# A change to a kernel

A Trainium2 kernel in raw Bass. Each change is traced through the code before it is run; then its result is given, and at the end why.

## The inputs

From the reference program:

~~~python
D_MODEL = 1024
BATCH = 1
SEQ = 256
DEPTH = 1
N_MEM = 256
NORM_EPS = 1e-6
NEG_INF = -1e30
MIX_WIDTH = D_MODEL
MOBA_WIDTH = MIX_WIDTH // 2
RET_WIDTH = MIX_WIDTH - MOBA_WIDTH
MOBA_HEAD_DIM = 64
MOBA_HEADS = MOBA_WIDTH // MOBA_HEAD_DIM
MOBA_BLOCK = 256
MOBA_TOPK = 3
MOBA_Q_BLOCK = 32
ROPE_THETA = 500000.0
ROPE_DIM = MOBA_HEAD_DIM // 4
RET_HEADS = 4
RET_V_DIM = RET_WIDTH // RET_HEADS
RET_QK_DIM = RET_V_DIM // 2
RET_CHUNK = 128
RET_THETA = 10000.0
CROSS_HEADS = 4
CROSS_HEAD_DIM = D_MODEL // CROSS_HEADS
D_FF = -(-8 * D_MODEL // (3 * 256)) * 256
W_MQ = MOBA_WIDTH
W_MK = MOBA_WIDTH
W_MV = MOBA_WIDTH
W_RQ = RET_HEADS * RET_QK_DIM
W_RK = RET_HEADS * RET_QK_DIM
W_RV = RET_WIDTH
W_RG = RET_WIDTH
IN_PROJ_WIDTH = W_MQ + W_MK + W_MV + W_RQ + W_RK + W_RV + W_RG
DEPTH_2 = 2
Q_BLOCK = 128
D_FF_2 = 4 * D_MODEL
N_EVEN = (DEPTH_2 + 1) // 2
N_ODD = DEPTH_2 // 2
A_HEADS = 8
A_HEAD_DIM = 64
A_WIDTH = A_HEADS * A_HEAD_DIM
A_ROT_DIM = A_HEAD_DIM // 4
def setup_inputs(seed=0):
    out = dict(first_inputs(seed))
    for name, value in second_inputs(seed + 1).items():
        if name != "x":
            out[name + "_2"] = value
    return out
def setup_inputs(seed=0):
    import zlib
    import numpy as np
    out = dict(_drawn_inputs(seed))
    spreads = {}
    factors = {'norm_mix_pre_2': 2.751,
     'norm_mix_post_2': 4.777,
     'norm_ffn_pre_2': 4.437,
     'norm_ffn_post_2': 4.962,
     'odd_q_norm_2': 8.0,
     'odd_kv_norm_2': 6.608}
    for name, (base, spread) in spreads.items():
        noise = np.random.default_rng([zlib.crc32(name.encode()), seed]).standard_normal(out[name].shape)
        drawn = base * np.exp(spread * noise) if base else spread * noise
        out[name] = __import__('jax').numpy.asarray(drawn.astype(out[name].dtype))
    for name, factor in factors.items():
        out[name] = (out[name] * factor).astype(out[name].dtype)
    return out
~~~

## The kernel

This version passes the check below. Parts that the changes do not touch are left out, as marked.

~~~python
from contextlib import ExitStack
import concourse.bass as bass
import numpy as np
from concourse import mybir
F32 = mybir.dt.float32
F32R = mybir.dt.float32r
I32 = mybir.dt.int32
ALU = mybir.AluOpType
ACT = mybir.ActivationFunctionType
AX = mybir.AxisListType.X
P = 128
SEQ, D = 256, 1024
TT = SEQ // P
KC = D // P
# ... lines 15 to 23 left out
RING = 4
RAW = 2
# ... lines 26 to 32 left out
SIZES, FIRST = [], {}
# ... lines 34 to 39 left out
def block_kernel(nc, A, out, stop=99):
    with ExitStack() as ctx:
        def sb(name, shape, dt=F32):
            return ctx.enter_context(nc.sbuf_tensor(name, shape, dt))
        def sem(name):
            return ctx.enter_context(nc.semaphore(name))
# ... lines 46 to 50 left out
        hT_hi = sb("hT_hi", [P, KC, SEQ], F32R)
        hT_lo = sb("hT_lo", [P, KC, SEQ], F32R)
        gT_hi = sb("gT_hi", [P, KC, SEQ], F32R)
        gT_lo = sb("gT_lo", [P, KC, SEQ], F32R)
        gain = sb("gain", [P, GAIN_SLOTS, D])
        arena = sb("arena", [P, 12288])
        work = sb("work", [P, 6, 512])
# ... lines 58 to 68 left out
        PS = ctx.enter_context(nc.psum_tensor("PS", [P, 8, 512], F32))
# ... lines 70 to 72 left out
        def region(at, *shape):
            n = int(np.prod(shape))
            v = arena[:, at:at + n]
            if len(shape) == 2:
                return v.rearrange("p (a b) -> p a b", b=shape[1])
            if len(shape) == 3:
                return v.rearrange("p (a b c) -> p a b c", b=shape[1], c=shape[2])
            return v
        def acc(t, width=None):
            v = PS[:, 2 * t:2 * t + 2, :]
            return v if width is None else v[:, :, 0:width]
# ... lines 84 to 95 left out
        acc_half = sem("acc_half")
        acc_copied = sem("acc_copied")
        tb_ready = sem("tb_ready")
        tb_high = sem("tb_high")
        tb_free = [sem(f"tb_free{i}") for i in range(4)]
        ss_ready = sem("ss_ready")
        rstd_ready = sem("rstd_ready")
        h_ready = sem("h_ready")
        x_ready = sem("x_ready")
        dve_step = sem("dve_step")
# ... lines 106 to 108 left out
        class Steps:
            def __init__(self, eng, s):
                self.eng, self.s, self.n = eng, s, 0
            def mark(self, ins):
                self.n += 1
                ins.then_inc(self.s, 1)
            def wait(self):
                self.eng.wait_ge(self.s, self.n)
            def link(self, ins):
                self.mark(ins)
                self.wait()
        def out_banks(a, t):
            return PS[:, t, :] if a.H * a.dv == 512 else acc(t).rearrange("p a b -> p (a b)")
        class Attention:
            def __init__(self, name, heads, dv, scale, causal_blocks, q, k, v):
# ... lines 124 to 127 left out
                width = self.cols[1][1]
# ... lines 129 to 135 left out
                self.turned = sem(name + "_turned")
                self.copied = sem(name + "_copied")
                self.summed = sem(name + "_summed")
                self.mx = sb(name + "_mx", [P, heads, TT])
# ... lines 140 to 186 stand in the diff
            def __init__(self, name, chunks, cols, up_name, down_name, gated, rows):
                self.rows = rows
                self.up_bank = [PS[:, 4 + (rows + t) % 4, :] for t in range(TT)]
# ... lines 190 to 196 left out
                self.turned = sem(name + "_turned")
                self.high = sem(name + "_high")
                self.low = sem(name + "_low")
            def rows_of(self, tile, c, t):
                at = self.blocks if c == self.n - 1 else 0
                return tile[:, at:at + self.blocks, t * P:(t + 1) * P]
        ffn = Mlp("ffn", FF_CHUNKS, 256, "w_gu", "w_dn", True, 8 * 4 + 2)
        mlps = [Mlp("mlp0", MLP_CHUNKS, 512, "w1_0", "w2_0", False, CONV_BANK + 6), Mlp("mlp1", MLP_CHUNKS, 512, "w1_1", "w2_1", False, CONV_BANK + 38)]
# ... lines 205 to 212 stand in the diff
        @block.sync
        def _(sp):
            for t in range(TT):
                sp.dma_start(x[:, t, :], A["x"][:, t, :]).then_inc(x_loaded[t], 16)
            def load(u, src, it=None):
                if u >= RAW:
                    sp.wait_ge(w_low, u - RAW + 1 if it is None else it * 4 + (u - RAW + 1))
                dst = w_raw[:, u % RAW, 0:SIZES[u]]
                sp.dma_start(dst, src).then_inc(w_loaded[u % RAW], 16)
# ... lines 222 to 228 left out
            def hidden_layer(m):
                up, down = A[m.up], A[m.down]
# ... lines 231 to 277 left out
        def _(pool):
# ... lines 279 to 293 left out
            def norms(n, width=D):
                for _ in range(n):
                    inverse_root(width, done[0], 1, ss_ready, done[0] + 1, rstd_ready)
                    done[0] += 1
            def convolve():
# ... lines 299 to 302 left out
                for shift in range(3):
                    n = SEQ - shift
                    w = taps[:, :, 2 - shift:3 - shift].to_broadcast([P, 4, n])
                    if shift == 0:
                        steps.link(pool.tensor_tensor(y_conv, uT, w, ALU.mult))
                    else:
                        steps.link(pool.tensor_tensor(y_tap[:, :, 0:n], uT[:, :, 0:n], w, ALU.mult))
# ... lines 310 to 317 stand in the diff
            load_gain()
            if stop < 1:
                return
# ... lines 321 to 326 stand in the diff
            load_gain()
            load_gain()
            if stop < 2:
# ... lines 330 to 332 left out
            load_gain()
            norms(2 * TT)
            load_gain()
# ... lines 336 to 341 stand in the diff
            load_gain()
            norms(2 * TT)
            load_gain()
# ... lines 345 to 352 stand in the diff
            load_gain()
            norms(TT)
        @block.scalar
        def _(act):
            steps = Steps(act, act_step)
            n = {"split": 0, "tb": 0, "half": 0, "used": 0, "x": 0, "norm": 0, "copied": 0}
            def split(u, size, it=None):
                if u >= len(SIZES):
                    return
                loaded, used = 16 * (u // RAW + 1), u - RING + 1
                if it is not None:
                    loaded, used = it * (16 * 4 // RAW) + loaded, it * 4 + used
                act.wait_ge(w_loaded[u % RAW], loaded)
                if u >= RING:
                    act.wait_ge(w_used, used)
                act.activation(w_hi[:, u % RING, 0:size], w_raw[:, u % RAW, 0:size], ACT.Copy).then_inc(w_high, 1)
            def split_to(u):
                while n["split"] <= min(u, len(SIZES) - 1):
                    split(n["split"], SIZES[n["split"]])
                    n["split"] += 1
            def high_banks(count, dst):
                for i in range(count):
                    act.wait_ge(tb_ready, n["tb"] + 1)
                    d, blocks = dst(i)
                    act.activation(d, PS[:, 4 + n["tb"] % 4, 0:blocks * P].rearrange("p (b m) -> p b m", m=P),
                                   ACT.Copy).then_inc(tb_high, 1)
                    n["tb"] += 1
            def high_rows(tile, *tiles):
                for t in tiles or range(TT):
                    high_banks(2, lambda i: (tile[:, 4 * i:4 * i + 4, t * P:(t + 1) * P], 4))
            def plain_banks(count, dst, parity=0):
# ... lines 384 to 392 stand in the diff
                    n["half"] += 1
                    act.wait_ge(acc_half, n["half"])
                else:
                    act.wait_ge(w_used, n["used"])
            def group(units, dsts, mid=None):
                split_to(n["used"] + 3)
                n["used"] += units
                for t in range(TT):
                    wait_acc(t)
                    for dst, src in dsts(t):
                        ins = act.activation(dst, src, ACT.Copy)
                    ins.then_inc(acc_copied, 1)
# ... lines 405 to 412 stand in the diff
                act.activation(square_out if out is None else out, src, ACT.Square,
                               accum_out=ssq[:, n["norm"]:n["norm"] + 1]).then_inc(ss_ready, 1)
                n["norm"] += 1
# ... lines 416 to 449 left out
            def attention(a):
                for hd in range(a.H):
                    act.wait_ge(a.maxed, hd + 1)
                    if hd >= 3:
                        act.wait_ge(a.turned, hd - 2)
                    for t in range(TT):
                        c0, c1 = a.cols[t]
                        src = a.S[hd % 3][:, c0:c1] if a.masked else PS[:, 4 + hd % 2, c0:c1]
# ... lines 458 to 465 stand in the diff
                return whole(lambda t: tile[:, t, :].rearrange("p (a b) -> p a b", b=512))
            def mlp(m):
                def part(c, it=None):
                    for t in range(TT):
# ... lines 470 to 474 left out
                        if m.gated:
                            act.activation(part_tile[:, t, 0:256], m.up_bank[t][:, 0:256], ACT.Silu).then_inc(m.part, 1)
                        else:
                            act.activation(part_tile[:, t, :], m.up_bank[t], ACT.Relu).then_inc(m.part, 1)
                def high(c, it=None):
                    for t in range(TT):
                        k = 2 * c + t + 1
                        act.wait_ge(m.turned, k if it is None else it * 2 + k)
                        act.activation(m.rows_of(gT_hi, c, t),
                                       m.turn_bank[t][:, 0:m.cols].rearrange("p (b m) -> p b m", m=P), ACT.Copy).then_inc(m.high, 1)
# ... lines 485 to 513 left out
            high_rows(hT_hi)
            def sines():
# ... lines 516 to 525 stand in the diff
            for t in range(TT):
                act.wait_ge(ret_out, 4)
                act.activation(work[:, 4 + t, :], PS[:, 2 + t, :], ACT.Square).then_inc(ret_sq, 1)
# ... lines 529 to 545 left out
            for t in range(TT):
                wait_acc(t)
                act.activation(k_tok[:, t, :].rearrange("p (a b) -> p a b", b=512), PS[:, 4 + 2 * t:6 + 2 * t, :],
                               ACT.Copy).then_inc(acc_copied, 1)
# ... lines 550 to 564 left out
                return
            group(1, lambda t: [(ki_tok[:, t, 0:64], PS[:, 2 * t, 0:64]), (ki_tok[:, t, 64:128], PS[:, 2 * t, 0:64]),
# ... lines 567 to 573 stand in the diff
                    act.wait_ge(tb_ready, n["tb"] + 1)
                    if b >= 2:
                        act.wait_ge(idx_used, b - 1)
                    act.activation(work[:, 4 + b % 2, :], PS[:, 4 + n["tb"] % 4, :], ACT.Relu).then_inc(tb_free[n["tb"] % 4], 1)
                    n["tb"] += 1
            group(4, rows2(qk_tok), index_turned)
# ... lines 580 to 587 stand in the diff
                act.activation(hT_hi[:, 4 + c, :], y_conv[:, c, :], ACT.Copy).then_inc(conv_high, 1)
            high_banks(2, lambda i: (hT_hi[:, 0:4, i * P:(i + 1) * P], 4))
            boundary(4)
            mlp(mlps[0])
# ... lines 592 to 617 stand in the diff
            mlp(mlps[1])
            n["used"] = m_end(mlps[1])
# ... lines 620 to 623 left out
        def _(dve):
            steps = Steps(dve, dve_step)
# ... lines 626 to 632 left out
            def split_to(u):
                while n["split"] <= min(u, len(SIZES) - 1):
                    split(n["split"], SIZES[n["split"]])
                    n["split"] += 1
            def low_banks(count, dst, gains=0):
                for i in range(count):
                    n["high"] += 1
                    dve.wait_ge(tb_high, n["high"])
                    if i == count - 1 and gains:
                        dve.sem_inc(gain_used, gains)
                    hi, lo, blocks = dst(i)
                    dve.tensor_tensor(lo, PS[:, 4 + n["tb"] % 4, 0:blocks * P].rearrange("p (b m) -> p b m", m=P),
                                      hi.bitcast(F32), ALU.subtract).then_inc(tb_free[n["tb"] % 4], 1)
                    n["tb"] += 1
            def low_rows(hi, lo, gains=0, tiles=range(TT)):
                for t in tiles:
                    low_banks(2, lambda i: (hi[:, 4 * i:4 * i + 4, t * P:(t + 1) * P], lo[:, 4 * i:4 * i + 4, t * P:(t + 1) * P], 4),
                              gains if t == TT - 1 else 0)
            def plain_banks(count, dst, parity=1):
# ... lines 652 to 669 stand in the diff
                heads = rows.shape[2]
                x1, x2 = rows[:, :, :, at:at + half], rows[:, :, :, at + half:at + 2 * half]
                shape = [P, TT, heads, half]
                c, s = (v.unsqueeze(2).to_broadcast(shape) for v in (cos, sin))
                a = [work[:, k, 0:TT * heads * half].rearrange("p (t h d) -> p t h d", t=TT, h=heads) for k in range(4)]
                steps.wait()
                dve.tensor_tensor(a[0], x1, c, ALU.mult)
                dve.tensor_tensor(a[1], x2, s, ALU.mult)
                dve.tensor_tensor(a[2], x2, c, ALU.mult)
                steps.link(dve.tensor_tensor(a[3], x1, s, ALU.mult))
                dve.tensor_tensor(x1, a[0], a[1], ALU.subtract)
                return dve.tensor_tensor(x2, a[2], a[3], ALU.add)
            def heads_of(tile, d):
                return tile.rearrange("p t (h d) -> p t h d", d=d)
            def wait_gain(g):
                dve.wait_ge(gain_loaded[g % GAIN_SLOTS], 16 * (g // GAIN_SLOTS + 1))
            def scaled(dst, src, width=D, at=0, g=None):
                n["norm"] += 1
                dve.wait_ge(rstd_ready, n["norm"])
                gv = gain[:, n["gain"] % GAIN_SLOTS, at:at + width]
                if len(src.shape) == 3:
                    gv = gv.rearrange("p (a b) -> p a b", b=512)
                    dst = dst.rearrange("p (a b) -> p a b", b=512)
                return dve.scalar_tensor_tensor(out=dst, in0=src, scalar=rstd[:, n["norm"] - 1:n["norm"]], in1=gv,
                                                op0=ALU.mult, op1=ALU.mult)
# ... lines 695 to 807 left out
            def angles():
# ... lines 809 to 813 left out
                steps.wait()
                for s in range(2):
                    steps.mark(dve.tensor_scalar(k[:, :, s, :], a[:, :, s, :], 0.5 / np.pi, 0.25 * s, ALU.mult, ALU.add))
                steps.wait()
# ... lines 818 to 830 left out
                dve.wait_ge(const_loaded, 64)
                angles()
# ... lines 833 to 841 stand in the diff
            dve.wait_ge(decay_loaded, 16)
            for hd in range(4):
# ... lines 844 to 846 left out
                dve.tensor_tensor(work[:, hd % 2, 0:384], PS[:, 4 + hd % 2, 0:384], decay[:, hd, :], ALU.mult).then_inc(ret_decayed, 1)
# ... lines 848 to 853 left out
            dve.wait_ge(gate_ready, 1)
# ... lines 855 to 858 left out
            steps.wait()
            for t in range(TT):
                dve.tensor_tensor(h[:, t, 512:1024], h[:, t, 512:1024], sil[:, t, :], ALU.mult).then_inc(h_ready, 1)
# ... lines 862 to 890 left out
            cos4, sin4 = trig[:, :, 1, 8:24], trig[:, :, 0, 8:24]
            after_group(1)
            steps.mark(dve.tensor_scalar(wi, wi, 16**-0.5 * 64**-0.5, None, ALU.mult))
            rotate(heads_of(ki_tok, 64), 0, 8, cos3, sin3).then_inc(h_ready, 1)
            after_group(4)
            rotate(heads_of(qi_tok, 64), 0, 8, cos3, sin3).then_inc(h_ready, 1)
            def index_sum(first, last):
                for b in range(first, last):
                    t = 0 if b < 4 else 1
                    heads, width = (4, P) if t == 0 else (2, 2 * P)
                    c0, c1 = dsa.cols[t]
# ... lines 902 to 908 stand in the diff
                            ins = dve.tensor_scalar(score[:, c0:c1], rel, w, None, ALU.mult)
                        else:
                            ins = dve.scalar_tensor_tensor(out=score[:, c0:c1], in0=rel, scalar=w, in1=score[:, c0:c1],
# ... lines 912 to 914 left out
                        else:
                            ins.then_inc(idx_used, 1)
                            dve.wait_ge(idx_used, b + 1)
            def largest(t):
                m8 = dsa.mx[:].rearrange("p h t -> p (h t)")[:, 0:8]
                c0, c1 = dsa.cols[t]
# ... lines 921 to 929 left out
            rotate(heads_of(qk_tok, 64), 0, 8, cos3, sin3).then_inc(h_ready, 1)
            split_to(n["used"] + 3)
            index_sum(0, 6)
            after_group(4, lambda: index_sum(6, 12))
# ... lines 934 to 948 stand in the diff
                dve.wait_ge(conv_high, c + 1)
                dve.tensor_tensor(hT_lo[:, 4 + c, :], y_conv[:, c, :], hT_hi[:, 4 + c, :].bitcast(F32), ALU.subtract).then_inc(conv_low, 1)
            low_banks(2, lambda i: (hT_hi[:, 0:4, i * P:(i + 1) * P], hT_lo[:, 0:4, i * P:(i + 1) * P], 4))
            boundary(4)
            mlp(mlps[0])
# ... lines 954 to 984 stand in the diff
            boundary(4)
            mlp(mlps[1])
            add_to_stream()
        @block.tensor
        def _(pe):
            n = {"u": 0, "tb": 0, "h": 0, "copied": 0}
            def products(u, t, kc0, kcs, widths, bank, first, last, hi, lo):
                s, total = u % RING, sum(widths)
                tok = slice(t * P, (t + 1) * P)
                for k in range(kcs):
                    begin, end = first and k == 0, last and k == kcs - 1
                    for i, (rows, w) in enumerate(((hi, w_hi), (hi, w_lo), (lo, w_hi))):
                        at = k * total
                        for j, width in enumerate(widths):
                            mm = pe.matmul(bank(t, j)[:, 0:width], rows[:, kc0 + k, tok], w[:, s, at:at + width],
# ... lines 1000 to 1004 left out
            def copied():
                pe.wait_ge(acc_copied, n["copied"])
            def project(units, kcs, widths, hi=hT_hi, lo=hT_lo, kc0=0, copies=0, banks=0, rows=None, hooks=None):
# ... lines 1008 to 1028 left out
            def turn(sources, rows=P):
                if n["tb"] >= 4:
                    tb_done(pe, n["tb"] - 4)
                for i, src in enumerate(sources):
                    mm = pe.transpose(PS[0:rows, 4 + n["tb"] % 4, i * P:(i + 1) * P], src, ident[:])
                mm.then_inc(tb_ready, 1)
                n["tb"] += 1
            def turned(count):
                for i in range(count):
                    tb_done(pe, n["tb"] - count + i)
            def wait_h(k=1):
                n["h"] += k
                pe.wait_ge(h_ready, n["h"])
            def turn_rows(tile, ready=True, tiles=range(TT)):
                for t in tiles:
                    if ready:
                        wait_h()
                    for half in range(2):
                        turn([tile[:, t, P * (4 * half + b):P * (4 * half + b + 1)] for b in range(4)])
            def attention(a):
                def scores(hd):
# ... lines 1050 to 1056 left out
                    mm.then_inc(a.scores, 1)
                def turn_probs(hd):
                    pe.wait_ge(a.probs, hd + 1)
                    if hd >= 2:
                        pe.wait_ge(a.copied, hd - 1)
                    for b in range(a.cols[1][1] // P):
                        mm = pe.transpose(PS[:, 6 + hd % 2, b * P:(b + 1) * P], a.E[hd % 3][:, b * P:(b + 1) * P], ident[:])
                    mm.then_inc(a.turned, 1)
                def values(hd):
                    pe.wait_ge(a.copied, hd + 1)
                    for t in range(TT):
                        c0, c1 = a.cols[t]
                        blocks = (c1 - c0) // P
                        for s in range(blocks):
                            mm = pe.matmul(out_banks(a, t)[:, hd * a.dv:(hd + 1) * a.dv], a.ET[hd % 2][:, c0 + s * P:c0 + (s + 1) * P],
                                           a.v(hd, s), start=s == 0, stop=s == blocks - 1)
                    mm.then_inc(a.summed, 1)
# ... lines 1074 to 1078 left out
                    if hd >= 3:
                        values(hd - 3)
            def retention():
# ... lines 1082 to 1090 stand in the diff
                    pe.wait_ge(ret_decayed, hd + 1)
                    for t, blocks in enumerate(((0,), (1, 2))):
                        for i, b in enumerate(blocks):
                            mm = pe.matmul(PS[:, 2 + t, hd * P:(hd + 1) * P], work[:, hd % 2, b * P:(b + 1) * P],
                                           tok1[:, i, 2048 + P * hd:2048 + P * (hd + 1)], start=i == 0, stop=i == len(blocks) - 1)
                    mm.then_inc(ret_out, 1)
# ... lines 1097 to 1101 left out
            def mlp(m):
# ... lines 1103 to 1108 left out
                def up(c, it=None):
                    pe.wait_ge(m.hid, 2 * c if it is None else it * 2 + 2 * c)
                    u = m.u0 + 4 * c - 2
                    for j in range(2):
                        split_ready(u + j, it)
                        for t in range(TT):
                            mm = products(u + j, t, 4 * j, 4, [512], up_bank, j == 0, j == 1, hT_hi, hT_lo)
                            if t == 0 and j == 1:
                                mm.then_inc(m.up_done, 1)
# ... lines 1118 to 1180 left out
            def turn_parts(*parts):
                for tile, at in parts:
                    for t in range(TT):
                        turn([tile[:, t, at + P * b:at + P * (b + 1)] for b in range(4)])
            def after_h(step, k=1):
                def run():
                    wait_h(k)
                    step()
                return run
            def tile0():
                turn_rows(h, tiles=[0])
            def tile1():
                turn_rows(h, tiles=[1])
            wide = [512, 512]
# ... lines 1195 to 1202 stand in the diff
                return
            attention(moba)
            retention()
            turn_rows(h)
            project(4, 2, wide, rows=n["tb"] - 4, hooks={(1, 0): lambda: turn_rows(mem)})
            project(4, 2, wide, gT_hi, gT_lo, banks=4, copies=2, rows=n["tb"] - 4, hooks={(0, 0): lambda: turned(4)})
# ... lines 1209 to 1215 stand in the diff
            copied()
            turn_rows(q_tok, False)
            turned(4)
            attention(cross)
            turn_rows(h)
            rows = n["tb"] - 4
# ... lines 1222 to 1226 left out
            rows = n["tb"] - 2
            project(1, 8, [80], copies=2, rows=rows, hooks={(1, 0): tile1})
            project(4, 2, wide, copies=2)
            def turn_index():
                turn([ki_tok[:, t, :] for t in range(TT)])
                turn_rows(qi_tok, False)
            def index_products(first, last):
                for b in range(first, last):
                    t = 0 if b < 4 else 1
# ... lines 1236 to 1254 stand in the diff
            turned(4)
            attention(dsa)
            for t in range(TT):
# ... lines 1258 to 1261 left out
            project(4, 2, wide, hooks={(1, 3): tile0})
            mlp(mlps[0])
            tile0()
# ... lines 1265 to 1288 stand in the diff
            rows = n["tb"] - 4
            project(4, 2, wide, rows=rows, hooks={(1, 3): tile0})
            mlp(mlps[1])
# ... lines 1292 to 1295 left out
def by_shape():
# ... lines 1297 to 1301 left out
    first = np.power(theta, -np.arange(8, dtype=np.float32) * 2.0 / 16).astype(np.float32)
# ... lines 1303 to 1310 left out
    decay = np.zeros((P, 4, 3 * P))
    for head in range(4):
# ... lines 1313 to 1362 left out
~~~

## The check

Each version is built for the chip and then run in the instruction-level simulator with its race detector on. The run must end, and the outputs must be finite and agree with the reference within bounds. A version can fail by a data race, a semaphore race, a deadlock, NaN or inf, wrong values, a read of memory that it has not written, or a refusal by the build. The simulator fills memory that was never written with NaN and refuses most reads of bytes that still belong to an earlier tile.

## Change 1, to the kernel above

~~~diff
--- before.py
+++ after.py
@@ -140,47 +140,49 @@
                 self.nb = sb(name + "_nb", [P, heads, TT])
                 self.sums = sb(name + "_sums", [P, heads, TT])
                 self.inv = sb(name + "_inv", [P, heads, TT])
-        def pair_rows(tile, chunk0):
-            return lambda head, a, b: [tile[64 * (head % 2):64 * (head % 2) + 64, chunk0 + head // 2, a:b]]
+        def pair_rows(tile):
+            return lambda head, a, b: [tile[:, head // 2, a:b]]
+        def head_rows(tile):
+            return lambda head, a, b: [tile[:, head, a:b]]
         tok1 = region(0, TT, 3072)
-        qkT1 = region(6144, 8, SEQ)
-        rT = region(8192, 4, SEQ)
-        decay = region(9216, 4, 3 * P)
-        sil = region(10752, TT, 512)
+        qT1, kT1 = region(6144, 4, SEQ), region(7168, 8, SEQ)
+        rqT, rkT = region(9216, 2, SEQ), region(9728, 4, SEQ)
+        decay = region(10752, 4, 3 * P)
+        sil = tok1[:, :, 2560:3072]
         mem = region(0, TT, D)
         kv_tok = region(2048, 2, TT * D)
         k_tok, v_tok = region(2048, TT, D), region(4096, TT, D)
         q_tok = k_tok
         kT2, qT2 = region(6144, KC, SEQ), region(8192, KC, SEQ)
-        moba = Attention("moba", 8, 64, 64**-0.5, True, pair_rows(qkT1, 0), pair_rows(qkT1, 4),
+        moba = Attention("moba", 8, 64, 64**-0.5, True, pair_rows(qT1), head_rows(kT1),
                          lambda head, s: tok1[:, s, 1024 + 64 * head:1088 + 64 * head])
         cross = Attention("cross", 4, 256, 256**-0.5, False,
                           lambda head, a, b: [qT2[:, 2 * head + c, a:b] for c in range(2)],
                           lambda head, a, b: [kT2[:, 2 * head + c, a:b] for c in range(2)],
                           lambda head, s: v_tok[:, s, 256 * head:256 * head + 256])
         qi_tok, qiT = region(0, TT, D), region(2048, KC, SEQ)
-        qk_tok, qkT3 = region(8192, TT, D), region(4096, KC, SEQ)
+        qk_tok, qT3, kT3 = region(8192, TT, D), region(4096, 4, SEQ), region(2048, 8, SEQ)
         vg_tok, cx_tok = region(6144, TT, D), region(0, TT, D)
-        ki_tok, kiT = region(10240, TT, P), region(10496, SEQ)
-        score, left, keep = region(10752, 384), region(11136, 384), region(11520, 384)
-        wi = region(11904, TT, 16)
-        uT, gbT, y_conv, y_tap = (region(k, 4, SEQ) for k in (8192, 9216, 2048, 3072))
-        dsa = Attention("dsa", 8, 64, 64**-0.5, True, pair_rows(qkT3, 0), pair_rows(qkT3, 4),
+        ki_tok, kiT = region(10240, TT, P), region(10496, 2, SEQ)
+        score, left, keep = region(11008, 384), region(11392, 384), region(11776, 384)
+        wi = region(12160, TT, 16)
+        uT, gbT, y_conv, y_tap = (region(k, 4, SEQ) for k in (8192, 9216, 0, 1024))
+        dsa = Attention("dsa", 8, 64, 64**-0.5, True, pair_rows(qT3), head_rows(kT3),
                         lambda head, s: vg_tok[:, s, 64 * head:64 * head + 64])
         dsa.mask = keep
-        stage = region(0, TT, 768)
+        stages = (region(0, TT, 768), h[:, :, 0:768])
         qT4, kT4 = region(1536, 16, SEQ), region(5632, 16, SEQ)
         v4 = region(9728, TT, 1024)
         d_tok, k_rope = region(9728, TT, 672), region(11776, TT, 32)
         mla = Attention("mla", 16, 64, 96**-0.5, True,
-                        lambda head, a, b: [qT4[0:96, head, a:b]], lambda head, a, b: [kT4[0:96, head, a:b]],
+                        head_rows(qT4), head_rows(kT4),
                         lambda head, s: v4[:, s, 64 * head:64 * head + 64])
-        by_parity = list(range(0, 16, 2)) + list(range(1, 16, 2))
         ret_scores, ret_decayed, ret_out = sem("ret_scores"), sem("ret_decayed"), sem("ret_out")
         ret_sq, ret_ss, ret_rstd = sem("ret_sq"), sem("ret_ss"), sem("ret_rstd")
         gate_ready = sem("gate_ready")
         angle_ready, trig_ready = sem("angle_ready"), sem("trig_ready")
-        idx_rel, idx_used = sem("idx_rel"), sem("idx_used")
+        idx_used = sem("idx_used")
+        padded = sem("padded")
         phase1_done = sem("phase1_done")
         CONV_BANK = 12 * 4 + 2 + 1 + 12
         class Mlp:
@@ -205,8 +207,28 @@
         hidden, part_tile = region(0, TT, 512), region(1024, TT, 512)
         def m_end(m):
             return m.u0 + 4 * m.n
-        def slices(*parts):
-            return lambda i: (parts[i // 2][:, :, (i % 2) * P:(i % 2 + 1) * P], P, 4)
+        ALL, LOW, HIGH = slice(0, P), slice(0, 64), slice(64, P)
+        def token_cols(t):
+            return slice(t * P, (t + 1) * P)
+        def paired(tile):
+            return lambda i: [(tile[:, :, token_cols(i)], ALL, slice(0, 4))]
+        def padded_heads(tile, first=0):
+            count = tile.shape[1]
+            blocks = slice(first, first + count // 2)
+            return lambda i: [(tile[LOW, 0:count:2, token_cols(i)], LOW, blocks), (tile[HIGH, 1:count:2, token_cols(i)], HIGH, blocks)]
+        def in_turn(*parts):
+            return lambda i: parts[i // 2](i % 2)
+        def tiles2(tile):
+            return lambda i: [(tile[:, 4 * (i % 2):4 * (i % 2) + 4, token_cols(i // 2)], ALL, slice(0, 4))]
+        def heads96(tile, g):
+            return lambda i: [(tile[0:96, 8 * g + 4 * (i % 2):8 * g + 4 * (i % 2) + 4, token_cols(i // 2)], slice(0, 96), slice(0, 4))]
+        turned_qk1 = in_turn(paired(qT1), padded_heads(kT1))
+        turned_qk3 = lambda i: (paired(qT3) if i % 2 == 0 else padded_heads(kT3))(i // 2)
+        turned_r = lambda i: [(rqT[:, :, token_cols(i)], ALL, slice(0, 2))] + padded_heads(rkT, 2)(i)
+        turned_ki = lambda i: [(kiT[LOW, 0, :].rearrange("p (b m) -> p b m", m=P), LOW, slice(0, 2)),
+                               (kiT[HIGH, 1, :].rearrange("p (b m) -> p b m", m=P), HIGH, slice(0, 2))]
+        def bank_part(n, rows, blocks):
+            return PS[rows, 4 + n % 4, blocks.start * P:blocks.stop * P].rearrange("p (b m) -> p b m", m=P)
         def tb_done(eng, n):
             eng.wait_ge(tb_free[n % 4], n // 4 + 1)
         block = ctx.enter_context(nc.Block())
@@ -310,8 +332,11 @@
                         steps.link(pool.tensor_tensor(y_conv[:, :, shift:SEQ], y_conv[:, :, shift:SEQ], y_tap[:, :, 0:n], ALU.add))
                 pool.tensor_tensor(y_conv, y_conv, gbT, ALU.mult).then_inc(conv_ready, 1)
             load_gain()
+            pool.memset(kT1, 0.0)
+            pool.memset(rkT, 0.0).then_inc(padded, 1)
             steps.link(pool.memset(neg_half[:], -0.5))
             norms(TT)
+            pool.wait_ge(acc_half, 1)
             for _ in range(GAIN_SLOTS - 1):
                 load_gain()
             pool.dma_start(decay.rearrange("p a b -> p (a b)"), A["decay"]).then_inc(decay_loaded, 16)
@@ -321,6 +346,7 @@
             inverse_root(128, 40, 8, ret_ss, TT, ret_rstd)
             pool.wait_ge(phase1_done, 1)
             pool.dma_start(mem, A["mem"]).then_inc(mem_loaded, 16)
+            pool.memset(kiT, 0.0).then_inc(padded, 1)
             norms(TT)
             load_gain()
             norms(2 * TT)
@@ -336,6 +362,8 @@
             load_gain()
             if stop < 3:
                 return
+            tb_done(pool, CONV_BANK - 5)
+            pool.memset(kT3, 0.0).then_inc(padded, 1)
             convolve()
             norms(2 * TT)
             load_gain()
@@ -345,8 +373,11 @@
             load_gain()
             if stop < 5:
                 return
-            norms(TT, 384)
-            norms(TT, 256)
+            pool.memset(arena[96:P, 1536:9728], 0.0).then_inc(padded, 1)
+            pool.wait_ge(padded, 4)
+            for t in range(TT):
+                norms(1, 384)
+                norms(1, 256)
             load_gain()
             norms(2 * TT)
             load_gain()
@@ -384,9 +415,9 @@
                 for i in range(count):
                     if i % 2 == parity:
                         act.wait_ge(tb_ready, n["tb"] + 1)
-                        d, rows, blocks = dst(i)
-                        act.activation(d, PS[0:rows, 4 + n["tb"] % 4, 0:blocks * P].rearrange("p (b m) -> p b m", m=P),
-                                       ACT.Copy).then_inc(tb_free[n["tb"] % 4], 1)
+                        for place, rows, blocks in dst(i):
+                            ins = act.activation(place, bank_part(n["tb"], rows, blocks), ACT.Copy)
+                        ins.then_inc(tb_free[n["tb"] % 4], 1)
                     n["tb"] += 1
             def wait_acc(t):
                 if t == 0:
@@ -405,8 +436,10 @@
                     n["copied"] += 1
                     if t == 0:
                         if mid:
+                            split_to(n["used"])
                             mid()
                         split_to(n["used"] + 2)
+                split_to(n["used"] + 3)
             def square(src, out=None):
                 if n["norm"]:
                     act.wait_ge(ss_ready, n["norm"])
@@ -458,8 +491,6 @@
                         ins = act.activation(a.E[hd % 3][:, c0:c1], src, ACT.Exp, bias=a.nb[:, hd, t:t + 1],
                                              scale=a.scale, accum_out=a.sums[:, hd, t:t + 1])
                     ins.then_inc(a.probs, 1)
-            def tiles2(tile):
-                return lambda i: (tile[:, 4 * (i % 2):4 * (i % 2) + 4, (i // 2) * P:(i // 2 + 1) * P], P, 4)
             def whole(tile, width=512):
                 return lambda t: [(tile(t), acc(t) if width == 512 else acc(t, width))]
             def rows2(tile):
@@ -516,10 +547,11 @@
                 act.wait_ge(angle_ready, 1)
                 act.activation(trig[:].rearrange("p a b c -> p (a b c)"), work[:, 3, 0:96], ACT.Sin).then_inc(trig_ready, 1)
             group(4, rows2(tok1[:, :, 0:1024]), sines)
-            group(4, rows2(tok1[:, :, 1024:2048]), lambda: plain_banks(4, slices(qkT1[:, 0:4, :], qkT1[:, 4:8, :])))
-            group(4, rows2(tok1[:, :, 2048:3072]), lambda: plain_banks(2, slices(rT)))
+            act.wait_ge(padded, 1)
+            group(4, rows2(tok1[:, :, 1024:2048]), lambda: plain_banks(4, turned_qk1))
+            group(4, rows2(tok1[:, :, 2048:3072]), lambda: plain_banks(2, turned_r))
             act.wait_ge(acc_copied, n["copied"])
-            act.activation(sil, tok1[:, :, 2560:3072], ACT.Silu).then_inc(gate_ready, 1)
+            act.activation(sil, sil, ACT.Silu).then_inc(gate_ready, 1)
             if stop < 1:
                 return
             attention(moba)
@@ -567,7 +599,8 @@
                                 (wi[:, t, :], PS[:, 2 * t, 64:80])])
             group(4, rows2(qi_tok))
             def index_turned():
-                plain_banks(1, lambda i: (kiT.rearrange("p (b m) -> p b m", m=P), P, 2))
+                act.wait_ge(padded, 2)
+                plain_banks(1, turned_ki)
                 plain_banks(4, tiles2(qiT), 1)
             def index_relu(first, last):
                 for b in range(first, last):
@@ -580,8 +613,9 @@
             split_to(n["used"] + 3)
             index_relu(0, 6)
             group(4, rows2(vg_tok), lambda: index_relu(6, 12))
-            group(4, rows2(cx_tok), lambda: plain_banks(4, tiles2(qkT3)))
-            plain_banks(4, slices(uT, gbT))
+            act.wait_ge(padded, 3)
+            group(4, rows2(cx_tok), lambda: plain_banks(4, turned_qk3))
+            plain_banks(4, in_turn(paired(uT), paired(gbT)))
             attention(dsa)
             for c in range(4):
                 act.wait_ge(conv_ready, 1)
@@ -592,26 +626,31 @@
             boundary_after(mlps[0])
             if stop < 5:
                 return
-            group(4, lambda t: [(d_tok[:, t, 0:384], PS[:, 2 * t, 0:384]), (d_tok[:, t, 384:672], PS[:, 2 * t + 1, 0:288])])
-            act.wait_ge(acc_copied, n["copied"])
+            split_to(n["used"] + 3)
+            n["used"] += 4
+            e = n["used"]
+            n["copied"] += TT
             for t in range(TT):
-                square(d_tok[:, t, 0:384], out=work[:, 4, 0:384])
-            for t in range(TT):
-                square(d_tok[:, t, 384:640], out=work[:, 4, 0:256])
-            high_banks(4, lambda i: (hT_hi[:, 0:4, (i // 2) * P:(i // 2 + 1) * P], 4) if i % 2 == 0 else
-                       (hT_hi[:, 4:5, (i // 2) * P:(i // 2 + 1) * P], 1))
-            def turned_heads(tile, g):
-                return lambda i: (tile[0:96, 8 * g + 4 * (i % 2):8 * g + 4 * (i % 2) + 4, (i // 2) * P:(i // 2 + 1) * P], 96, 4)
-            for g in range(2):
-                group(3, lambda t: [(stage[:, t, :].rearrange("p (a b) -> p a b", b=384), acc(t, 384))])
-                plain_banks(4, turned_heads(qT4, g))
-            for g in range(2):
-                group(1, lambda t: [
-                    (stage[:, t, :].rearrange("p (h d) -> p h d", d=96)[:, :, 0:64],
-                     acc(t).rearrange("p a b -> p (a b)").rearrange("p (h d) -> p h d", d=128)[:, :, 0:64]),
-                    (v4[:, t, 512 * g:512 * g + 512].rearrange("p (h d) -> p h d", d=64),
-                     acc(t).rearrange("p a b -> p (a b)").rearrange("p (h d) -> p h d", d=128)[:, :, 64:128])])
-                plain_banks(4, turned_heads(kT4, g))
+                wait_acc(t)
+                square(PS[:, 2 * t, 0:384], out=work[:, 4, 0:384])
+                square(PS[:, 2 * t + 1, 0:256], out=work[:, 4, 0:256])
+                split_to(e + 2 * t)
+                high_banks(2, lambda i: (hT_hi[:, 4 * i:4 + i, t * P:(t + 1) * P], 4 - 3 * i))
+                split_to(e + 1 + t)
+            act.wait_ge(padded, 4)
+            def queries(g):
+                return lambda t: [(stages[g][:, t, :].rearrange("p (a b) -> p a b", b=384), acc(t, 384))]
+            def keys(g):
+                def parts(t):
+                    heads = acc(t).rearrange("p a b -> p (a b)").rearrange("p (h d) -> p h d", d=128)
+                    return [(stages[g][:, t, :].rearrange("p (h d) -> p h d", d=96)[:, :, 0:64], heads[:, :, 0:64]),
+                            (v4[:, t, 512 * g:512 * g + 512].rearrange("p (h d) -> p h d", d=64), heads[:, :, 64:128])]
+                return parts
+            group(3, queries(0))
+            group(3, queries(1), lambda: plain_banks(4, heads96(qT4, 0)))
+            group(1, keys(0), lambda: plain_banks(4, heads96(qT4, 1)))
+            group(1, keys(1), lambda: plain_banks(4, heads96(kT4, 0)))
+            plain_banks(4, heads96(kT4, 1))
             attention(mla)
             high_rows(hT_hi)
             boundary(4)
@@ -652,18 +691,17 @@
                 for i in range(count):
                     if i % 2 == parity:
                         dve.wait_ge(tb_ready, n["tb"] + 1)
-                        d, rows, blocks = dst(i)
-                        dve.tensor_copy(d, PS[0:rows, 4 + n["tb"] % 4, 0:blocks * P].rearrange("p (b m) -> p b m", m=P))\
-                            .then_inc(tb_free[n["tb"] % 4], 1)
+                        for place, rows, blocks in dst(i):
+                            ins = dve.tensor_copy(place, bank_part(n["tb"], rows, blocks))
+                        ins.then_inc(tb_free[n["tb"] % 4], 1)
                     n["tb"] += 1
-            def tiles2(tile):
-                return lambda i: (tile[:, 4 * (i % 2):4 * (i % 2) + 4, (i // 2) * P:(i // 2 + 1) * P], P, 4)
             def after_group(units, mid=None):
                 split_to(n["used"] + 3)
                 n["used"] += units
                 if mid:
+                    split_to(n["used"])
                     mid()
-                split_to(n["used"] + 2)
+                split_to(n["used"] + 3)
                 n["copied"] += TT
                 dve.wait_ge(acc_copied, n["copied"])
             def rotate(rows, at, half, cos, sin):
@@ -833,9 +871,10 @@
             after_group(4, angles_ready)
             dve.wait_ge(trig_ready, 1)
             rotate(heads_of(tok1[:, :, 0:1024], 64), 0, 8, cos_a, sin_a).then_inc(h_ready, 1)
-            after_group(4, lambda: plain_banks(4, slices(qkT1[:, 0:4, :], qkT1[:, 4:8, :])))
+            dve.wait_ge(padded, 1)
+            after_group(4, lambda: plain_banks(4, turned_qk1))
             rotate(heads_of(tok1[:, :, 1536:2048], 64), 0, 32, cos_r, sin_r).then_inc(h_ready, 1)
-            after_group(4, lambda: plain_banks(2, slices(rT)))
+            after_group(4, lambda: plain_banks(2, turned_r))
             if stop < 1:
                 return
             attention(moba)
@@ -902,7 +941,7 @@
                     tb_done(dve, n["tb"])
                     n["tb"] += 1
                     for j in range(heads):
-                        head = by_parity[heads * (b - 4 * t) + j]
+                        head = heads * (b - 4 * t) + j
                         rel = work[:, 4 + b % 2, j * width:(j + 1) * width]
                         w = wi[:, t, head:head + 1]
                         if head == 0:
@@ -934,15 +973,14 @@
             split_to(n["used"] + 3)
             steps.link(dve.tensor_tensor(score, score, causal[:], ALU.add))
             largest(0)
-            def after_tile0():
-                plain_banks(4, tiles2(qkT3))
-            after_group(4, after_tile0)
+            dve.wait_ge(padded, 3)
+            after_group(4, lambda: plain_banks(4, turned_qk3))
             for t in range(TT):
                 dve.tensor_tensor(cx_tok[:, t, 0:512], cx_tok[:, t, 0:512], cx_tok[:, t, 512:1024], ALU.mult).then_inc(h_ready, 1)
             largest(1)
             steps.link(dve.tensor_scalar(keep, left, -2e38, MASKED, ALU.is_gt, ALU.mult))
             steps.mark(dve.tensor_tensor(keep, keep, causal[:], ALU.add))
-            plain_banks(4, slices(uT, gbT))
+            plain_banks(4, in_turn(paired(uT), paired(gbT)))
             attention(dsa)
             normalise(dsa, h)
             for c in range(4):
@@ -954,31 +992,37 @@
             boundary_after(mlps[0])
             if stop < 5:
                 return
-            after_group(4)
-            steps.mark(rotate(heads_of(d_tok[:, :, 640:672], 32), 0, 16, cos4, sin4))
+            split_to(n["used"] + 3)
+            n["used"] += 4
+            e = n["used"]
+            n["copied"] += TT
             wait_gain(n["gain"])
             for t in range(TT):
-                steps.mark(scaled(d_tok[:, t, 0:384], d_tok[:, t, 0:384], 384))
-            steps.wait()
-            dve.tensor_copy(k_rope, d_tok[:, :, 640:672])
-            for t in range(TT):
-                scaled(d_tok[:, t, 384:640], d_tok[:, t, 384:640], 256, 384).then_inc(h_ready, 1)
+                scaled(d_tok[:, t, 0:384], PS[:, 2 * t, 0:384], 384)
+                steps.mark(dve.tensor_copy(d_tok[:, t, 640:672], PS[:, 2 * t + 1, 256:288]))
+                scaled(d_tok[:, t, 384:640], PS[:, 2 * t + 1, 0:256], 256, 384).then_inc(acc_copied, 1)
+                split_to(e + 2 * t)
+                low_banks(2, lambda i: (hT_hi[:, 4 * i:4 + i, t * P:(t + 1) * P], hT_lo[:, 4 * i:4 + i, t * P:(t + 1) * P], 4 - 3 * i), t)
+                split_to(e + 1 + t)
             n["gain"] += 1
-            low_banks(4, lambda i: (hT_hi[:, 0:4, (i // 2) * P:(i // 2 + 1) * P], hT_lo[:, 0:4, (i // 2) * P:(i // 2 + 1) * P], 4)
-                      if i % 2 == 0 else
-                      (hT_hi[:, 4:5, (i // 2) * P:(i // 2 + 1) * P], hT_lo[:, 4:5, (i // 2) * P:(i // 2 + 1) * P], 1), 1)
-            def turned_heads(tile, g):
-                return lambda i: (tile[0:96, 8 * g + 4 * (i % 2):8 * g + 4 * (i % 2) + 4, (i // 2) * P:(i // 2 + 1) * P], 96, 4)
-            for g in range(2):
-                after_group(3)
-                rotate(heads_of(stage, 96), 64, 16, cos4, sin4).then_inc(h_ready, 1)
-                plain_banks(4, turned_heads(qT4, g))
-            for g in range(2):
-                after_group(1)
+            steps.link(rotate(heads_of(d_tok[:, :, 640:672], 32), 0, 16, cos4, sin4))
+            steps.link(dve.tensor_copy(k_rope, d_tok[:, :, 640:672]))
+            dve.wait_ge(padded, 4)
+            def rope_beside(g):
                 for t in range(TT):
-                    dve.tensor_copy(stage[:, t, :].rearrange("p (h d) -> p h d", d=96)[:, :, 64:96],
-                                    k_rope[:, t, :].unsqueeze(1).to_broadcast([P, 8, 32])).then_inc(h_ready, 1)
-                plain_banks(4, turned_heads(kT4, g))
+                    ins = dve.tensor_copy(stages[g][:, t, :].rearrange("p (h d) -> p h d", d=96)[:, :, 64:96],
+                                          k_rope[:, t, :].unsqueeze(1).to_broadcast([P, 8, 32]))
+                ins.then_inc(h_ready, 1)
+            def queries_turned(g):
+                plain_banks(4, heads96(qT4, g))
+                rope_beside(g)
+            after_group(3)
+            rotate(heads_of(stages[0], 96), 64, 16, cos4, sin4).then_inc(h_ready, 1)
+            after_group(3, lambda: queries_turned(0))
+            rotate(heads_of(stages[1], 96), 64, 16, cos4, sin4).then_inc(h_ready, 1)
+            after_group(1, lambda: queries_turned(1))
+            after_group(1, lambda: plain_banks(4, heads96(kT4, 0)))
+            plain_banks(4, heads96(kT4, 1))
             attention(mla)
             normalise(mla, h)
             low_rows(hT_hi, hT_lo)
@@ -1082,9 +1126,8 @@
                 def scores(hd):
                     if hd >= 2:
                         pe.wait_ge(ret_decayed, hd - 1)
-                    r = slice(64 * (hd % 2), 64 * (hd % 2) + 64)
                     for s, (c0, c1) in enumerate(((0, 2 * P), (2 * P, 3 * P))):
-                        mm = pe.matmul(PS[:, 4 + hd % 2, c0:c1], rT[r, 2 + hd // 2, s * P:(s + 1) * P], rT[r, hd // 2, s * P:SEQ],
+                        mm = pe.matmul(PS[:, 4 + hd % 2, c0:c1], rkT[:, hd, s * P:(s + 1) * P], rqT[:, hd // 2, s * P:SEQ],
                                        start=True, stop=True)
                     mm.then_inc(ret_scores, 1)
                 def values(hd):
@@ -1195,8 +1238,8 @@
             pe.wait_ge(ident_loaded, 16)
             turn_rows(h)
             project(4, 2, wide, rows=0, copies=2)
-            project(4, 2, wide, copies=2, hooks={(1, 0): after_h(lambda: turn_parts((tok1, 0), (tok1, 512)))})
-            project(4, 2, wide, copies=2, hooks={(1, 0): after_h(lambda: turn_parts((tok1, 1536)))})
+            project(4, 2, wide, copies=2, hooks={(1, 1): after_h(lambda: turn_parts((tok1, 0), (tok1, 512)))})
+            project(4, 2, wide, copies=2, hooks={(1, 1): after_h(lambda: turn_parts((tok1, 1536)))})
             copied()
             turned(4)
             if stop < 1:
@@ -1209,7 +1252,7 @@
             copied()
             turn_rows(h)
             turned(4)
-            project(4, 2, wide, gT_hi, gT_lo, copies=2, hooks={(1, 0): lambda: turn_rows(k_tok, False)})
+            project(4, 2, wide, gT_hi, gT_lo, copies=2, hooks={(1, 1): lambda: turn_rows(k_tok, False)})
             if stop < 2:
                 return
             project(4, 2, wide, copies=2)
@@ -1236,19 +1279,18 @@
                     heads, width = (4, P) if t == 0 else (2, 2 * P)
                     tb_done(pe, n["tb"] - 4)
                     for j in range(heads):
-                        head = by_parity[heads * (b - 4 * t) + j]
-                        r = slice(64 * (head % 2), 64 * (head % 2) + 64)
-                        mm = pe.matmul(PS[:, 4 + n["tb"] % 4, j * width:(j + 1) * width], qiT[r, head // 2, t * P:(t + 1) * P],
-                                       kiT[r, 0:width], start=True, stop=True)
+                        head = heads * (b - 4 * t) + j
+                        mm = pe.matmul(PS[:, 4 + n["tb"] % 4, j * width:(j + 1) * width], qiT[:, head // 2, t * P:(t + 1) * P],
+                                       kiT[:, head % 2, 0:width], start=True, stop=True)
                     mm.then_inc(tb_ready, 1)
                     n["tb"] += 1
-            project(4, 2, wide, copies=2, hooks={(1, 0): after_h(turn_index, 2)})
+            project(4, 2, wide, copies=2, hooks={(1, 1): after_h(turn_index, 2)})
             turned(4)
             turned(5)
             index_products(0, 3)
             project(4, 2, wide, copies=2, hooks={(0, 1): lambda: index_products(3, 6), (1, 0): lambda: index_products(6, 8),
                                                  (1, 1): lambda: index_products(8, 10), (1, 2): lambda: index_products(10, 12)})
-            project(4, 2, wide, copies=2, hooks={(1, 0): after_h(lambda: turn_rows(qk_tok, False))})
+            project(4, 2, wide, copies=2, hooks={(1, 1): after_h(lambda: turn_rows(qk_tok, False))})
             wait_h(2)
             assert n["tb"] == CONV_BANK
             turn_parts((cx_tok, 0), (vg_tok, 512))
@@ -1265,24 +1307,25 @@
             if stop < 5:
                 return
             rows = n["tb"] - 2
-            project(4, 2, [384, 288], copies=2, rows=rows, hooks={(1, 0): tile1})
-            for t in range(TT):
-                wait_h()
+            def turn_latents(t):
+                pe.wait_ge(acc_copied, n["down"] + 1 + t)
                 turn([d_tok[:, t, P * b:P * (b + 1)] for b in range(4)])
                 turn([d_tok[:, t, 4 * P:5 * P]])
-            turned(4)
-            def turn_heads():
+            def turn_heads(g):
                 for t in range(TT):
                     for half in range(2):
-                        turn([stage[:, t, 96 * (4 * half + b):96 * (4 * half + b + 1)] for b in range(4)], 96)
-            for g in range(2):
-                project(3, 1, [384, 384], copies=2)
-                wait_h()
-                turn_heads()
-            for g in range(2):
-                project(1, 2, wide, kc0=3, copies=2)
-                wait_h(2)
-                turn_heads()
+                        turn([stages[g][:, t, 96 * (4 * half + b):96 * (4 * half + b + 1)] for b in range(4)], 96)
+            def turn_keys(g):
+                copied()
+                turn_heads(g)
+            n["down"] = n["copied"]
+            project(4, 2, [384, 288], copies=2, rows=rows, hooks={(1, 0): tile1, (1, 3): lambda: turn_latents(0)})
+            project(3, 1, [384, 384], copies=2, rows=n["tb"] - 2, hooks={(1, 0): lambda: turn_latents(1)})
+            project(3, 1, [384, 384], copies=2, hooks={(1, 1): after_h(lambda: turn_heads(0))})
+            project(1, 2, wide, kc0=3, copies=2, hooks={(1, 0): after_h(lambda: turn_heads(1), 2)})
+            project(1, 2, wide, kc0=3, copies=2, hooks={(1, 0): lambda: turn_keys(0)})
+            wait_h()
+            turn_keys(1)
             turned(4)
             attention(mla)
             turn_rows(h)
~~~

### Trace

1. Hunks in order.
- Arena relayout: `qT1` 6144–7168, `kT1` 7168–9216, `rqT` 9216–9728, `rkT` 9728–10752, `decay` 10752–12288, `sil` inside `tok1`; `qT3` 4096–5120, `kT3` 2048–4096, `kiT` 10496–11008, `wi` 12160–12192, `y_conv` 0–1024, `y_tap` 1024–2048; `stages` (arena 0–1536, `h`); semaphore `padded`.
- New destination lambdas, `bank_part`.
- Pool: memsets of `kT1`, `rkT`; wait on `acc_half`.
- Pool: memset of `kiT` after the `mem` DMA.
- Pool: `tb_done(pool, CONV_BANK - 5)`, memset of `kT3`.
- Pool: memset `arena[96:P, 1536:9728]`, `wait_ge(padded, 4)`, norms interleaved.
- Act `plain_banks`, `group`: several copies per bank, more `split_to`.
- Act phases 1 and 3: waits on `padded` 1, 2, 3; in-place Silu.
- Act MLA: squares from PSUM, staged heads.
- DVE: the same three kinds of change; `scaled` from PSUM increments `acc_copied`.
- PE: full-partition score matmuls, hooks moved to (1, 1), `turn_latents`, `turn_keys`.

2. `padded` count 1. `pool.memset(kT1, 0.0)` carries no increment; `pool.memset(rkT, 0.0).then_inc(padded, 1)` follows. Does the second cover the first? The Trainium skill, GPSIMD Engine Reference, says each core serves its own 16 partitions and takes instructions in turn. Both memsets span all 128 partitions, so completion of the second on all cores follows the first. Act and DVE wait `padded >= 1` before `plain_banks(4, turned_qk1)`. Covered.

3. Padded values. Head h of `kT1` gets LOW rows for even h, HIGH rows for odd h, from block h//2. `qT1[:, head // 2]` holds both heads of the pair, and the zero half removes the other head. For `turned_r`, blocks 0–1 are rq and blocks 2–3 are rk; `rkT[LOW, 0:4:2]` takes blocks 2:4, two heads against two blocks. `kiT[:, head % 2]` matches `qiT[:, head // 2]` in the same way, and `head == 0` still opens the sum. The arithmetic agrees.

4. Memset of `kiT`, words 10496–11008. In phase 1 those words are the tail of `rkT` (to 10752) and the start of `decay`. PE reads `rkT` in retention and DVE reads `decay`. The memset follows `pool.wait_ge(phase1_done, 1)`. The increment of `phase1_done` is in lines left out. It likely follows the retention `values` matmuls already, and each of those waits on `ret_decayed`, which follows the `decay` read, which follows the scores. `values(3)` waits `ret_decayed >= 4`, so all four heads are behind it. Phase 2 uses the arena up to 10240 only. No overlap remains open here.

5. `padded` values 2, 3, 4. Increment 2 comes after phase 1, increment 3 after bank 58, increment 4 after `stop < 5`. Each waiter passes long before the next increment can be issued: act's `padded >= 2` precedes bank 46, and increment 3 waits on bank 58. Each value has a single source.

6. Bank numbers. `CONV_BANK = 48 + 2 + 1 + 12 = 63`. Counting back from the assert: `turn_rows(qk_tok)` uses banks 59–62, the twelve index products 47–58, `qiT` 43–46, `kiT` 42. `tb_done(pool, 58)` waits `tb_free[2] >= 15`, raised by act's Relu of the last index product. All PE reads of `qiT` (2048–4096) are complete by then, since matmuls finish in order and `tb_ready` gated the Relu. The memset of `kT3` over the same words is ordered, and `padded >= 3` gates the copies. Act reaches that wait after `index_relu(6, 12)`, so no cycle forms.

7. `qT3` 4096–5120 and `qk_tok` 8192–10240 do not meet. `turned_qk3`: bank i = 0, 2 carry q of tiles 0, 1; i = 1, 3 carry k. This is the order of `turn_rows`.

8. `y_conv` and `y_tap` now lie on `cx_tok` (0–2048). PE reads `cx_tok[:, t, 0:512]` in banks 63 and 64. Can `convolve` write before those transposes? Its first product reads `uT`, copied from banks 63 and 64, so its waits must cover both; they stand in lines left out. Act's group writes and DVE's products on `cx_tok` precede through `wait_h(2)`. The waits that cover the copies into `uT` order it.

9. Memset `arena[96:P, 1536:9728]`. It follows pool's norms at the `mlp0` boundary. `part_tile` is 1024–2048 and overlaps; the preceding norms depend on `ss_ready` of the MLP output, which follows the last use of `part_tile`. `d_tok` and `v4` begin at 9728, `stages[0]` ends at 1536. The copies write only rows 0:96, and the waits on `padded >= 4` order PE's later reads. Start partition 96 is a quadrant start.

10. MLA latents, norm order. Act squares per t: 384 then 256. Pool `norms(1, 384)`, `norms(1, 256)` per t. DVE `scaled` in the same order. Indices agree.

11. MLA latents, PSUM banks. For t = 0 act reads bank 0 (`ss_ready` = N+1), waits, then reads bank 1 with `square(PS[:, 2 * t + 1, 0:256], ...)` (`ss_ready` = N+2). DVE runs:
- `scaled(d_tok[:, t, 0:384], PS[:, 2 * t, 0:384], 384)`, waiting `rstd_ready >= N+1`. That follows act's read of bank 0, so bank 0 is ordered.
- `dve.tensor_copy(d_tok[:, t, 640:672], PS[:, 2 * t + 1, 256:288])`, with no wait of its own. It reads bank 1, all 128 partitions.
- `scaled(... PS[:, 2 * t + 1, 0:256] ...)`, waiting `rstd_ready >= N+2`.

Is the copy ordered with act's square of bank 1? The last wait before it is `rstd_ready >= N+1`, which depends only on the first square. The wait for N+2 comes after the copy. Act's second square waits only on `ss_ready >= N+1`. Neither instruction waits for the other. The Trainium skill, PSUM — Partial Sum Buffer, states that two engines on one bank and quadrant collide, ScalarE read against VectorE read included, even on disjoint columns. Columns 0:256 and 256:288 of bank 1 are such a pair. The same holds for bank 3 at t = 1. This is an unordered PSUM bank conflict.

12. Against PE's writes the copy is safe: act's `wait_acc(t)` precedes the first square.

13. Remaining counts. With `n["down"]` = C, DVE raises `acc_copied` to C+1 and C+2; `turn_latents(t)` waits C+1+t. `h_ready`: DVE gives rotate 0, `rope_beside(0)`, rotate 1, `rope_beside(1)`; PE waits 1, then 2, then 1. `turn_keys(0)` follows `rope_beside(0)` through the wait of 2. Totals are four and four. Hook order inside `project` is left out, so a cycle there cannot be traced. Act's writes into `stages[1]` over `h` follow `tile1` by PE order through `acc_half`.

14. Weighing. The padding, counts and region reuse close on printed lines or on waits taken to cover a data dependence. The bank conflict of step 11 is missing its ordering on every schedule and is met at the first latent tile, before anything in the staged heads. The forecast is a failure by PSUM bank conflict between act's Square and DVE's copy on bank 1.

Verdict before the run: it fails with a data race (chance of passing: 30 in 100).

### Result

The version failed with a data race.

~~~text
PsumBankConflict: PSUM bank conflict (core 0): DVE READ(PS) and the earlier Activation READ(PS) both use PSUM bank 1, partitions 0-31, and nothing orders them: the earlier instruction is Activation instruction #382 and engine DVE is only synchronized with Activation instructions through #381.
Prior Instruction I-1261 : ACT Activation wait:S[ss_ready]>=25 out=[dt.float32@work_set+2048:[[3072, 128], [1, 256]], dt.float32@ssq_set+25:[[48, 128], [1, 1]]] in=[dt.float32@PS_set+512:[[4096, 128], [1, 256]], 0, 1, 0] func=ActivationFunctionType.Square  update:S[ss_ready]++1
Current Instruction I-2436 : DVE TensorCopy out=[dt.float32@arena_set+10368:[[12288, 128], [1, 32]]] in=[dt.float32@PS_set+768:[[4096, 128], [1, 32]]]  update:S[dve_step]++1
~~~

## Trying a fix

Step 11 found this fault. Activation #382, I-1261, is the Square of PS words 512 to 767 that raises ss_ready; DVE's I-2436 copies words 768 to 799 of the same bank 1. DVE is synchronized only through #381, the square of bank 0, exactly as that step derives from the copy's missing wait.

~~~diff
--- before.py
+++ after.py
@@ -1000,4 +1000,5 @@
             for t in range(TT):
                 scaled(d_tok[:, t, 0:384], PS[:, 2 * t, 0:384], 384)
+                dve.wait_ge(rstd_ready, n["norm"] + 1)
                 steps.mark(dve.tensor_copy(d_tok[:, t, 640:672], PS[:, 2 * t + 1, 256:288]))
                 scaled(d_tok[:, t, 384:640], PS[:, 2 * t + 1, 0:256], 256, 384).then_inc(acc_copied, 1)
~~~

After the first scaled, n["norm"] + 1 is the count that the second scaled waits for, so the copy now follows the second Square through ss_ready and Pool's rstd_ready, in both tiles. Act and Pool need nothing from DVE between the two squares, so no cycle arises, and no count changes. The mark and the acc_copied increment stay. What remains is a fault hidden later: staged heads, ring splits or moved hooks, partly unprinted. A pass is more likely than not. Chance of passing: 77 in 100.

The patched version passed the check.

The pass confirms that ordering the copy after the second Square removes the conflict, with counts and hooks left intact; the patched version was not run on a chip. The patch cures the fault, at both tiles, since the line stands in the loop. The copy now also waits for Pool's following norm, which is more than the bank needs, though the next `scaled` waits for it anyway.

## Why change 1 failed

The rule comes from the Trainium skill, PSUM — Partial Sum Buffer: two engines on one bank and quadrant at once collide, reads against reads and disjoint columns included. Before the change ScalarE alone read these banks here and squared `d_tok` in SBUF.

A chip would be harmed when the reads overlap: the skill reports status 1004 and wrong read data. This kernel on a chip: not run.

The trace in hindsight. Step 11 decided it, with the right pair, bank and cause. The same pair on bank 3 at t = 1 was not reached in the failing run, as the check stopped at bank 1; the added wait covers both tiles. Steps 4 and 8 rested on left-out lines (the increment of `phase1_done`, the waits in `convolve`), and step 13 left the hook order of `project` open. The patched version keeps all those lines and passed, so the simulator found no race or cycle there. The runs showed no second fault.

To carry over. When a change makes ScalarE and VectorE read results straight from PSUM, check for each VectorE read that every ScalarE access to the same bank and quadrant is ordered on one side of it, whatever columns they touch: either the waits ahead of the read follow that access, or that access waits for the read. An instruction without its own wait is held back by the waits ahead of it, not by one behind it.
